# A change to a kernel

A Trainium2 kernel in raw Bass. Each change is traced through the code before it is run; then its result is given, and at the end why.

## The inputs

From the reference program:

~~~python
D_MODEL = 1024
BATCH = 1
SEQ = 1024
DEPTH = 1
MEM_LEN = 256
EPS = 1e-6
NEG = -1e30
MAX_POS_OFFSET = 4096
MLA_HEADS = 4
MLA_NOPE = 64
MLA_ROPE = 32
MLA_V = 64
MLA_Q_RANK = 192
MLA_KV_RANK = 128
MLA_OUT = MLA_HEADS * MLA_V
ROPE_THETA = 10000.0
LRU_WIDTH = 512
LRU_BLOCKS = 8
LRU_BLOCK = LRU_WIDTH // LRU_BLOCKS
CONV_W = 4
LRU_C = 8.0
DIFF_HEADS = 4
DIFF_DK = 32
DIFF_DV = 2 * DIFF_DK
DIFF_QK = DIFF_HEADS * 2 * DIFF_DK
DIFF_OUT = DIFF_HEADS * DIFF_DV
MIX_WIDTH = MLA_OUT + LRU_WIDTH + DIFF_OUT
IN_SPLITS = (
    MLA_Q_RANK,
    MLA_Q_RANK + MLA_KV_RANK,
    MLA_Q_RANK + MLA_KV_RANK + MLA_ROPE,
    MLA_Q_RANK + MLA_KV_RANK + MLA_ROPE + LRU_WIDTH,
    MLA_Q_RANK + MLA_KV_RANK + MLA_ROPE + 2 * LRU_WIDTH,
    MLA_Q_RANK + MLA_KV_RANK + MLA_ROPE + 2 * LRU_WIDTH + DIFF_QK,
    MLA_Q_RANK + MLA_KV_RANK + MLA_ROPE + 2 * LRU_WIDTH + 2 * DIFF_QK,
)
N_BUCKETS = 32
MAX_DIST = 128
CROSS_HEADS = 4
CROSS_DH = D_MODEL // CROSS_HEADS
~~~

The reference program's inputs, by name, type and shape:

~~~text
x: float32 [1, 1024, 1024]
mem: float32 [1, 256, 1024]
positions: int32 [1, 1024]
rel_bias: float32 [32, 4]
norm_mix: float32 [1, 1024]
w_in: float32 [1, 1024, 2144]
mla_q_norm: float32 [1, 192]
mla_w_uq: float32 [1, 192, 384]
mla_kv_norm: float32 [1, 128]
mla_w_ukv: float32 [1, 128, 512]
lru_conv_w: float32 [1, 4, 512]
lru_conv_b: float32 [1, 512]
lru_w_a: float32 [1, 8, 64, 64]
lru_b_a: float32 [1, 8, 64]
lru_w_x: float32 [1, 8, 64, 64]
lru_b_x: float32 [1, 8, 64]
lru_lambda: float32 [1, 512]
diff_lambda: float32 [1, 4, 32]
diff_norm: float32 [1, 64]
out_norm_mla: float32 [1, 256]
out_norm_lru: float32 [1, 512]
w_out: float32 [1, 1024, 1024]
norm_cross: float32 [1, 1024]
norm_mem: float32 [1, 1024]
w_cq: float32 [1, 1024, 1024]
w_ckv: float32 [1, 1024, 2048]
w_co: float32 [1, 1024, 1024]
norm_ffn: float32 [1, 1024]
peer_w_q: float32 [1, 1024, 1024]
peer_keys: float32 [1, 2, 128, 64]
peer_u: float32 [1, 16384, 1024]
peer_v: float32 [1, 16384, 1024]
norm_final: float32 [1024]
~~~

## The kernel

This version passes the check below. Parts that the changes do not touch are left out, as marked.

~~~python
import math
from contextlib import ExitStack
import concourse.bass as bass
import numpy as np
from concourse import mybir
F32 = mybir.dt.float32
I32 = mybir.dt.int32
U32 = mybir.dt.uint32
ALU = mybir.AluOpType
ACT = mybir.ActivationFunctionType
AX_X = mybir.AxisListType.X
P = 128
D = 1024
KT = D // P
SEQ = 1024
NB = SEQ // P
MEM = 256
MT = MEM // P
EPS = 1e-6
NEG = -1e30
MLA_H, NOPE, ROPE, MLA_V = 4, 64, 32, 64
Q_RANK, KV_RANK = 192, 128
MLA_SCALE = 1.0 / math.sqrt(NOPE + ROPE)
ROPE_THETA = 10000.0
LRU_W, LRU_G, CONV_W = 512, 64, 4
LT = LRU_W // P
DIFF_H, DK, DV = 4, 32, 64
DIFF_SCALE = 1.0 / math.sqrt(DK)
LAM_INIT = 0.8 - 0.6 * math.exp(-0.3 * 0)
CROSS_H = 4
CROSS_SCALE = 1.0 / math.sqrt(D // CROSS_H)
BUCKETS, MAX_DIST = 32, 128
HEADS, NKEYS, TOPK = 8, 128, 16
EXPERTS = HEADS * TOPK
HALF = 512
# ... lines 36 to 42 stand in the diff
BLOCK_SLICES = 2 * (IN_TILES + 4 * KT)
W_SHIFT = (-MEM_SLICES) % W_RING
BAND = 2 * SEQ - P
_COLS = [("mix", KT), ("cross", KT), ("mem", KT), ("ffn", KT), ("qn", 2), ("kvn", 1), ("yn", KT), ("conv_w", CONV_W * LT),
         ("conv_b", LT), ("gate_b", 2 * LT), ("lam", LT), ("freq", 1), ("sign", 1)]
COL, N_COLS = {}, 0
for _name, _n in _COLS:
    COL[_name] = N_COLS
    N_COLS += _n
def bucket_starts():
    exact = BUCKETS // 2
    out = [float(j) for j in range(1, exact + 1)]
    for j in range(1, BUCKETS - exact):
        out.append(float(math.ceil(exact * (MAX_DIST / exact) ** (j / (BUCKETS - exact)))))
    return out
TWO_PI_A = 6.28125
TWO_PI_B = float(np.float32(np.round((2 * math.pi - TWO_PI_A) * 2 ** 21) / 2 ** 21))
TWO_PI_C = 2 * math.pi - TWO_PI_A - TWO_PI_B
ROUND = 1.5 * 2.0 ** 23
PIECES = [("norm_mix", 1.5), ("project_0", 3.9), ("project_1", 5.9), ("project_2", 4.2), ("latents", 0.9),
          ("project_3", 4.2), ("project_4", 2.4), ("mla_up", 1.5), ("conv", 0.8), ("gates", 2.8), ("recur", 2.1),
          ("mla_0", 3.8), ("mla_1", 3.4), ("mla_2", 2.6), ("mla_3", 2.4), ("diff_0", 3.9), ("diff_1", 4.4),
          ("diff_2", 4.5), ("diff_3", 4.4), ("join", 1.4), ("mix_out", 8.9), ("norm_cross", 1.5), ("cross_q", 8.5),
          ("cross_scores", 0.8), ("cross_mix", 1.5), ("cross_out", 8.9), ("norm_ffn", 1.5), ("peer_q", 8.5),
          ("peer_scores", 1.5), ("top_0", 3.9), ("choose_0", 7.5), ("top_1", 5.0), ("choose_1", 9.0)]
FRONT_END = EXPERTS
def on_vector(j):
    return j % SHARE == SHARE - 1
def sum_index(j):
    return j - j // SHARE
def spans():
    total, done, out = sum(n for _, n in PIECES), 0, []
    for name, n in PIECES:
        out.append((name, FRONT_END * done / total, FRONT_END * (done + n) / total))
# ... lines 77 to 94 stand in the diff
        def pb(name, cols):
            return ctx.enter_context(nc.psum_tensor(name, [P, cols], F32))
# ... lines 97 to 103 stand in the diff
        cols = sb("cols", [P, N_COLS])
        ffn_row = sb("ffn_row", [P, D])
        wuq = sb("wuq", [P, 2, MLA_H * P])
        wukv = sb("wukv", [P, 2, MLA_H * NOPE])
        wgate = sb("wgate", [P, 2, LT, P])
        keys = sb("keys", [P, 2 * NKEYS])
        mem_k = sb("mem_k", [P, KT, MEM])
        mem_v = sb("mem_v", [P, MT, D])
        k_mla = sb("k_mla", [NOPE + ROPE, MLA_H, SEQ])
        v_mla = sb("v_mla", [P, NB, MLA_H * MLA_V])
        k_diff = sb("k_diff", [P, 2, SEQ])
        v_diff = sb("v_diff", [P, NB, DIFF_H * DV])
        x_next = sb("x_next", [P, D])
        x_cur = sb("x_cur", [P, D])
        h_cur = sb("h_cur", [P, D])
        xs = sb("xs", [P, D])
        hT = sb("hT", [P, KT, P])
        e0 = sb("e0", [P, D])
        e1 = sb("e1", [P, D])
        pT = sb("pT", [P, KT, P])
        bias_t = sb("bias_t", [P, 2, SEQ])
        x_in = bias_t[:, 1, :]
        feat_a = sb("feat_a", [P, KT * P])
        feat_b = sb("feat_b", [P, KT * P])
        conv_in = sb("conv_in", [P, LT, P + CONV_W - 1])
        rope_t = sb("rope_t", [NOPE + ROPE, 2, P])
        k_swap = sb("k_swap", [NOPE + ROPE, P])
        h_last = sb("h_last", [P, LT])
        small = sb("small", [P, 128])
        gates_c = sb("gates_c", [P, 2 * LT])
        lru_c = sb("lru_c", [P, 2 * LT])
        lam_t = sb("lam_t", [P, 8])
        pos_i = sb("pos_i", [P, NB], I32)
        pos_q = sb("pos_q", [P, NB])
# ... lines 138 to 145 stand in the diff
        coef = acts
        diag = sb("diag", [P, 4, P])
        out_stat = sb("out_stat", [P, 8])
        latent = feat_a[:, 0:3 * P].rearrange("p (a t) -> p a t", a=3)
        latent_n = feat_a[:, 3 * P:6 * P].rearrange("p (a t) -> p a t", a=3)
        q_diff = feat_a[:, 6 * P:8 * P].rearrange("p (a t) -> p a t", a=2)
        q_mla = feat_b[:, 0:4 * P].rearrange("p (a t) -> p a t", a=4)
        gelu_g = feat_b[:, 4 * P:8 * P].rearrange("p (a t) -> p a t", a=4)
        feat_q = feat_a[:, :].rearrange("p (a t) -> p a t", a=KT)
        cross_oT = feat_b[:, :].rearrange("p (a t) -> p a t", a=KT)
        lru_x = e0[:, 0:512].rearrange("p (a t) -> p a t", a=LT)
        lru_a = e0[:, 512:1024].rearrange("p (a t) -> p a t", a=LT)
        lru_t = e1[:, 0:512].rearrange("p (a t) -> p a t", a=LT)
        lru_i = e1[:, 512:1024].rearrange("p (a t) -> p a t", a=LT)
        table = dots[:, 0:BUCKETS * DIFF_H]
        steps_t = acts[:, 0:(BUCKETS - 1) * DIFF_H]
        top_v = feat_b[:, 0:256].rearrange("p (a k) -> p a k", k=TOPK)
        top_i = feat_b[:, 256:512].bitcast(U32).rearrange("p (a k) -> p a k", k=TOPK)
        top_f = feat_b[:, 512:768].rearrange("p (a k) -> p a k", k=TOPK)
        best_v = feat_b[:, 768:896].rearrange("p (a k) -> p a k", k=TOPK)
        best_i = feat_b[:, 896:1024].bitcast(U32).rearrange("p (a k) -> p a k", k=TOPK)
        pick = pT[:, 0:4, :]
        pick_i = pT[:, 4:6, :].bitcast(U32)
        ids_next, g_next = pT[:, 6, :].bitcast(U32), pT[:, 7, :]
        mem_t = rows[:, 14:16, :].rearrange("p a (k m) -> p (a k) m", m=MEM)
        near = SEQ - 2 * P
        band = [rows[:, 2 * h:2 * h + 2, :].rearrange("p a c -> p (a c)") for h in range(DIFF_H + 1)]
        ahead = rows[:, 13, :]
        gap, dist, hidden = ahead[:, 0:256], ahead[:, 256:512], ahead[:, 512:768]
        ps_sum = pb("ps_sum", D)
        ps_p = [pb("ps_p0", 512), pb("ps_p1", 512)]
        ps_s = pb("ps_s", D)
# ... lines 178 to 180 left out
        cols_in, rows_in, pos_in, mem_in = sem("cols_in"), sem("rows_in"), sem("pos_in"), sem("mem_in")
        consts_in = sem("consts_in")
        w_landed = [sem(f"w_landed{i}") for i in range(W_RING)]
        w_used = sem("w_used")
        consts_made = sem("consts_made")
        ones_made = sem("ones_made")
        ahead_made = sem("ahead_made")
        dve_step, act_step, pool_step = sem("dve_step"), sem("act_step"), sem("pool_step")
        band_step, near_step, any_step, top_step = (sem(n) for n in ("band_step", "near_step", "any_step", "top_step"))
        pre = {n: sem("pre_" + n) for n in
               ("square", "xs", "turned", "memT", "k_out", "v_out", "abs", "exp", "lamsum",
                "lamexp", "rope_arg", "rope_done", "rope_stored", "band", "stored", "flag", "steps", "gaps", "near")}
        x_landed, rope_landed = sem("x_landed"), sem("rope_landed")
        bias_landed, bias_used = [sem("bias_landed0"), sem("bias_landed1")], sem("bias_used")
        handed = sem("handed")
        squared, scaled, turned, hT_made = sem("squared"), sem("scaled"), sem("turned"), sem("hT_made")
        proj_out = [sem(f"proj_out{g}") for g in range(5)]
        lat_sq, lat_sum, lat_n = sem("lat_sq"), sem("lat_sum"), sem("lat_n")
        up_q, up_k, up_v, q_swap, q_nope, q_rope, k_rope, kv_out = (sem(n) for n in (
            "up_q", "up_k", "up_v", "q_swap", "q_nope", "q_rope", "k_rope", "kv_out"))
        conv_done, gate_ps, gate_out, decay_out, root_in, root_out = (sem(n) for n in (
            "conv_done", "gate_ps", "gate_out", "decay_out", "root_in", "root_out"))
        lru_sq, lru_sum, lru_done = sem("lru_sq"), sem("lru_sum"), sem("lru_done")
        s_ps, s_max, s_exp, w_done = sem("s_ps"), sem("s_max"), sem("s_exp"), sem("w_done")
        p_turned, pT_made, pv_ps = sem("p_turned"), sem("pT_made"), sem("pv_ps")
        y_made, y_turned, yT_made = sem("y_made"), sem("y_turned"), sem("yT_made")
        out_added = sem("out_added")
        q_out = sem("q_out")
        c_ps, c_max, c_exp, c_norm, c_turned, c_pT, co_ps, co_out = (sem(n) for n in (
            "c_ps", "c_max", "c_exp", "c_norm", "c_turned", "c_pT", "co_ps", "co_out"))
# ... lines 211 to 219 stand in the diff
        fin_sum, fin_sq, fin_made, fin_stored = sem("fin_sum"), sem("fin_sq"), sem("fin_made"), sem("fin_stored")
        class Steps:
            def __init__(self, semaphore):
                self.sem, self.origin, self.n = semaphore, 0, 0
            def start(self, origin):
                self.origin, self.n = origin, 0
            def note(self, ins):
                ins.then_inc(self.sem, 1)
                self.n += 1
            def settle(self, eng):
                eng.wait_ge(self.sem, self.origin + self.n)
            def run(self, eng, ins):
                self.note(ins)
                self.settle(eng)
        def ge(eng, semaphore, value):
            if isinstance(value, int) and value <= 0:
                return
            eng.wait_ge(semaphore, value)
# ... lines 238 to 243 left out
        class Pace:
            def __init__(self, position):
                self.position, self.at, self.bp = position, 0, None
                self.first = self.last = 0
            def start(self, bp):
                self.at, self.bp = 0, bp
            def to(self, r):
                if self.bp is not None:
                    for p in range(self.at, r):
                        self.position(self.bp, p)
# ... lines 254 to 262 left out
        def counter(eng, name):
            reg = eng.alloc_register(name)
            eng.reg_mov(reg, 0)
            return reg
        wide = [NB]
        def key_tiles(b):
            return 2 if isinstance(b, int) else wide[0]
        def wait_more(eng, semaphore, waited, n):
            eng.wait_ge(semaphore, eng.snap(waited) + n)
            eng.reg_add(waited, waited, n)
        block = ctx.enter_context(nc.Block())
        @block.sync
        def _(sp):
            def load_w(i, n):
                slot = (i + W_SHIFT) % W_RING if isinstance(n, int) and n < MEM_SLICES else (i - MEM_SLICES) % W_RING
                ge(sp, w_used, n - W_RING + 1)
# ... lines 279 to 284 left out
            sp.dma_start(rows[:, 11, :].bitcast(I32), positions.partition_broadcast(P)).then_inc(pos_in, 16)
            sp.dma_start(pos_i[:, :], pos_cols).then_inc(pos_in, 16)
            sp.dma_start(table[:, :], rel_bias.partition_broadcast(P)).then_inc(rows_in, 16)
            sp.dma_start(g_cur[:, 0:4 * DK], diff_lambda.partition_broadcast(P)).then_inc(rows_in, 16)
# ... lines 289 to 303 left out
            def store_mask():
# ... lines 305 to 311 left out
                with sp.Else():
                    for reg, value in ((row_at, 0), (col_at, 0), (row_step, P), (col_step, 0)):
                        sp.reg_mov(reg, value)
                    with sp.Fori(0, NB) as b:
                        for h in range(DIFF_H + 1):
                            sp.wait_ge(ones_made, 1)
                            sp.wait_ge(pre["band"], b * (DIFF_H + 1) + (h + 1))
                            sp.dma_start(bias_d[h, bass.ds(b * P, P), 0:SEQ], rows[:, h, :]).then_inc(pre["stored"], 16)
                    sp.wait_ge(pre["stored"], 16 * NB * (DIFF_H + 1))
                sp.nop()
            def store_band(h, n):
                sp.dma_start(bias_d[h, 0:P, :], rows[:, 2 * h:2 * h + 2, :].rearrange("p a c -> p (a c)")[:, 0:BAND])\
                  .then_inc(pre["stored"], 16)
                sp.wait_ge(pre["stored"], 16 * n)
            def store_biases():
# ... lines 327 to 331 left out
                with sp.Else():
                    sp.nop()
                sp.nop()
# ... lines 335 to 337 left out
            def load_bias(b, h):
                turn = (h + 1) % (DIFF_H + 1)
                at, left = sp.snap(row_at, min_val=0, max_val=SEQ - P), sp.snap(col_at, min_val=0, max_val=SEQ - P)
# ... lines 341 to 343 left out
                else:
                    ge(sp, bias_used, b * (DIFF_H + 1) + max(turn - 1, 0))
                sp.dma_start(bias_t[:, turn % 2, :], bias_d[h, bass.ds(at, P), bass.ds(left, SEQ)]).then_inc(bias_landed[turn % 2], 16)
# ... lines 347 to 349 left out
            def load_x(b):
# ... lines 351 to 353 left out
                ge(sp, bias_used, b * (DIFF_H + 1) - 1)
                sp.dma_start(x_in[:, :], x[bass.ds(b * P, P), :]).then_inc(x_landed, 16)
            def load_rope(b):
                sp.wait_ge(ones_made, 1)
                ge(sp, q_rope, b)
                ge(sp, k_rope, b)
                sp.dma_start(rope_t[NOPE:NOPE + ROPE, :, :],
                             rope_d[:, :, bass.ds(b * P, P)].rearrange("c r t -> r c t")).then_inc(rope_landed, 16)
# ... lines 362 to 391 left out
            def load_gain(b):
                sp.wait_ge(ones_made, 1)
                sp.wait_ge(ids_handed, 2 * b + 2)
                sp.dma_start(e1[:, :], final_gain.partition_broadcast(P)).then_inc(gain_landed, 16)
            pace = Pace(None)
            pace.run(front, 0)
            with sp.Fori(1, NB) as b:
                pace.run(front, b)
                load_gain(b)
            sp.wait_ge(fin_stored, 16 * NB)
        @block.gpsimd
        def _(pool):
            pool.memset(ident[:, :], 0.0).then_inc(pool_step, 1)
            pool.iota(iota_i[:, :], [[1, TOPK]], base=0, channel_multiplier=0).then_inc(consts_made, 1)
            pool.iota(rows[:, 13, :].bitcast(I32), [[1, SEQ]], base=0, channel_multiplier=-1).then_inc(consts_made, 1)
            pool.wait_ge(pool_step, 1)
            pool.affine_select(out=ident[:, :], in_=ident[:, :], compare_op=ALU.not_equal, fill=1.0, base=0,
# ... lines 409 to 442 stand in the diff
                wait()
                for j, start in enumerate(bucket_starts()):
                    for m, h in zip(mask, heads):
                        add(pool.tensor_scalar(m, dist, start, steps_t[:, j * DIFF_H + h:j * DIFF_H + h + 1], ALU.is_ge, ALU.mult))
                    wait()
                    for m, d in zip(mask, dst):
                        add(pool.tensor_tensor(d, d, m, ALU.add))
                    wait()
            pool.wait_ge(consts_made, 3)
            pool.tensor_copy(ahead, ahead.bitcast(I32)).then_inc(ahead_made, 1)
            pool.wait_ge(ahead_made, 1)
            pool.wait_ge(pre["steps"], 1)
            pool.wait_ge(pre["flag"], 1)
            jumps = pool.alloc_register("jumps_pool")
            pool.reg_load(jumps, flag[0:1, 0:1])
            with pool.If_eq(jumps, 0):
                band_steps = Steps(band_step)
                mask = [rows[:, 10, h * 256:(h + 1) * 256] for h in range(DIFF_H)]
# ... lines 461 to 468 left out
                pool.nop().then_inc(pre["gaps"], 1)
# ... lines 470 to 478 left out
            with pool.Else():
                dist_any, hidden_any = rows[:, 5, :], rows[:, 11, :]
                mask = [rows[:, 6 + h, :] for h in range(DIFF_H)]
                tiles = [rows[:, h, :] for h in range(DIFF_H + 1)]
                first_ahead, own = lam_t[:, 6:7], lam_t[:, 7:8]
                any_waited, noted = counter(pool, "any_waited"), [0]
# ... lines 485 to 490 left out
                stored_waited = counter(pool, "stored_waited")
# ... lines 492 to 494 left out
                with pool.Fori(0, NB) as b:
                    add(pool.tensor_copy(own, pos_q[:, bass.ds(b, 1)]))
                    wait()
                    add(pool.tensor_scalar(dist_any, rows[:, 12, :], own, -1.0, ALU.subtract, ALU.mult))
                    wait()
                    add(pool.tensor_scalar(dist_any, dist_any, 0.0, None, ALU.max))
                    add(pool.memset(tiles[DIFF_H], 0.0))
                    wait()
                    bias_of(add, wait, dist_any, mask, tiles[0:DIFF_H], range(DIFF_H))
                    add(pool.tensor_scalar(hidden_any, ahead, first_ahead, NEG, ALU.is_gt, ALU.mult))
                    wait()
                    add(pool.tensor_scalar(first_ahead, first_ahead, float(P), None, ALU.add))
                    wait()
                    for h in range(DIFF_H + 1):
                        pool.tensor_tensor(tiles[h], tiles[h], hidden_any, ALU.add).then_inc(pre["band"], 1)
                    wait_more(pool, pre["stored"], stored_waited, 16 * (DIFF_H + 1))
# ... lines 511 to 524 stand in the diff
        def _(pe):
            def mem_slice(i):
                slot = (i + W_SHIFT) % W_RING
                before = sum(1 for j in range(i) if (j + W_SHIFT) % W_RING == slot)
                pe.wait_ge(w_landed[slot], 16 * (before + 1))
                return w_ring[:, slot, :]
            uses0 = [sum(1 for j in range(MEM_SLICES) if (j + W_SHIFT) % W_RING == s) for s in range(W_RING)]
            def block_slice(b, i):
                slot = i % W_RING
                pe.wait_ge(w_landed[slot], 16 * (BLOCK_SLICES // W_RING) * b + 16 * (uses0[slot] + i // W_RING + 1))
                return w_ring[:, slot, :]
            pe.wait_ge(consts_made, 3)
            for t in range(MT):
                pe.wait_ge(pre["xs"], t + 1)
                for g in range(2):
                    if t:
                        pe.wait_ge(pre["memT"], 2 * (t - 1) + g + 1)
# ... lines 542 to 545 left out
            for f in range(KT):
                if f >= 4 and f % 2 == 0:
                    pe.wait_ge(pre["k_out"], f // 2 - 1)
                for half in range(2):
                    w = mem_slice(2 * f + half).rearrange("p (k c) -> p k c", k=4)
                    for k in range(4):
                        kt = 4 * half + k
# ... lines 553 to 571 left out
            def col_tile(b, i, dst):
                for half in range(2):
                    w = block_slice(b, 2 * i + half).rearrange("p (k c) -> p k c", k=4)
                    for k in range(4):
                        kt = 4 * half + k
                        ins = pe.matmul(dst, w[:, k, :], hT[:, kt, :], start=(kt == 0), stop=(kt == KT - 1))
                    ins.then_inc(w_used, 1)
            def project(b, g, first, n):
# ... lines 580 to 583 left out
                for i in range(n):
# ... lines 585 to 588 left out
                    else:
                        for half in range(2):
                            w = block_slice(b, 2 * (first + i) + half).rearrange("p (k c) -> p k c", k=4)
                            for k in range(4):
                                kt = 4 * half + k
# ... lines 594 to 638 left out
            def scores(b, n):
                ge(pe, s_max, 12 * b + n)
                for c0, c1 in key_spans(b):
                    if n < MLA_H:
                        ins = pe.matmul(ps_s[:, c0:c1], q_mla[0:NOPE + ROPE, n, :], k_mla[:, n, c0:c1], start=True, stop=True)
                    else:
                        half = n - MLA_H
                        r = DK * (half % 4)
                        ins = pe.matmul(ps_s[:, c0:c1], q_diff[r:r + DK, half // 4, :], k_diff[r:r + DK, half // 4, c0:c1],
# ... lines 648 to 735 left out
                        ins = pe.matmul(ps_s[:, h * 2 * NKEYS:(h + 1) * 2 * NKEYS], feat_q[:, 4 * g + h, :], keys[:, :],
                                        start=True, stop=True)
                    ins.then_inc(k_ps, 1)
            front = {
                "norm_mix": lambda b: turn_x(b, 0), "latents": latents, "mla_up": mla_up, "gates": gates, "recur": recur,
                "join": join, "mix_out": mix_out, "norm_cross": lambda b: turn_x(b, 1),
                "cross_q": lambda b: queries(b, 0, 25), "cross_scores": cross_scores, "cross_mix": cross_mix,
                "cross_out": cross_out, "norm_ffn": lambda b: turn_x(b, 2), "peer_q": lambda b: queries(b, 1, 41),
                "peer_scores": peer_scores,
            }
            for g, (first, n) in enumerate([(0, 3), (3, 4), (7, 4), (11, 4), (15, 2)]):
                front[f"project_{g}"] = lambda b, g=g, first=first, n=n: project(b, g, first, n)
            for h in range(4):
                front[f"mla_{h}"] = lambda b, h=h: mla(b, h)
                front[f"diff_{h}"] = lambda b, h=h: diff(b, h)
            def add_row(bp, p):
                j = p - SUM_LAG
# ... lines 753 to 759 stand in the diff
                        ins = pe.matmul(ps_sum[:, c * 512:(c + 1) * 512], diag[:, n % 4, :], v_rows[:, j % G_RING, c * 512:(c + 1) * 512],
                                        start=(n == 0), stop=(n == SUM_ROWS - 1), skip_group_check=True)
                    ins.then_inc(v_used, 1)
            pace = Pace(add_row)
            pe.nop().then_inc(v_used, SUM_SLOTS)
            pe.wait_ge(consts_in, 80)
            pe.wait_ge(ones_made, 1)
            pace.run(front, 0)
            for first, last, wide[0] in LOOPS:
                with pe.Fori(first, last) as b:
                    pace.start(b - 1)
                    pace.run(front, b)
                    pace.to(END)
            pace.start(NB - 1)
            pace.to(END)
        @block.scalar
        def _(act):
            def copy(dst, src, scale=1.0):
                return act.activation(dst, src, ACT.Copy, scale=scale)
            def square_x(b, n):
                if n == 0:
                    act.wait_ge(x_landed, 16 * b + 16)
                    ge(act, handed, b)
# ... lines 783 to 799 left out
            for c in range(2):
# ... lines 801 to 804 left out
                if c == 0:
                    act.nop().then_inc(pre["rope_done"], 1)
# ... lines 807 to 820 left out
            def project_1(b):
# ... lines 822 to 824 left out
                copy(k_diff[:, :, bass.ds(b * P, P)], ps_p[1][:, 2 * P:4 * P].rearrange("p (a t) -> p a t", a=2)).then_inc(proj_out[1], 1)
# ... lines 826 to 833 left out
            def project_4(b):
                pace.part(1)
                act.wait_ge(w_used, products(b, 34))
                copy(v_diff[:, bass.ds(b, 1), :].rearrange("p a c -> p (a c)"), ps_p[0][:, 0:2 * P]).then_inc(proj_out[4], 1)
            def mla_up(b):
# ... lines 839 to 842 left out
                copy(k_mla[0:NOPE, :, bass.ds(b * P, P)], ps_p[0][0:NOPE, :].rearrange("p (a t) -> p a t", a=MLA_H)).then_inc(kv_out, 1)
                act.wait_ge(up_v, b + 1)
                copy(v_mla[:, bass.ds(b, 1), :].rearrange("p a c -> p (a c)"), ps_t[1][:, 0:MLA_H * MLA_V]).then_inc(kv_out, 1)
# ... lines 846 to 906 left out
                for g in range(2):
                    act.wait_ge(k_ps, 2 * b + g + 1)
                    copy((e0, e1)[g][:, :], ps_s[:, :]).then_inc(k_out, 1)
            def choose(b):
                pace.part(0.5)
                act.wait_ge(g_arg, b + 1)
                act.activation(g_next[:, :], g_next[:, :], ACT.Exp).then_inc(g_exp, 1)
            front = {
                "norm_mix": lambda b: None if isinstance(b, int) else square_x(b, 0), "project_0": project_0, "project_1": project_1, "project_2": project_2,
                "project_3": project_3, "project_4": project_4, "mla_up": mla_up, "gates": gates,
                "norm_cross": lambda b: square_x(b, 1), "cross_q": lambda b: queries(b, 0), "cross_scores": cross_scores,
                "cross_mix": cross_mix, "norm_ffn": lambda b: square_x(b, 2), "peer_q": lambda b: queries(b, 1),
                "peer_scores": peer_scores, "choose_1": choose,
            }
            for h in range(4):
                front[f"mla_{h}"] = lambda b, h=h: mla(b, h)
                front[f"diff_{h}"] = lambda b, h=h: diff(b, h)
# ... lines 924 to 930 stand in the diff
                    n = sum_index(j)
                    if j % STEP == 0:
                        act.wait_ge(coef_made, bp * STEPS + (j // STEP + 1))
                    act.wait_ge(v_used, bp * SUM_ROWS + (n + SUM_SLOTS - 3))
                    act.activation(diag[:, n % 4, :], ident[:, :], ACT.Copy, scale=coef[:, j:j + 1]).then_inc(diag_made, 1)
            def finish(bp):
                act.wait_ge(fin_sum, bp + 1)
                act.activation(e0[:, :], x_cur[:, :], ACT.Square, accum_out=out_stat[:, 0:1]).then_inc(fin_sq, 1)
                act.wait_ge(ones_made, 1)
                act.wait_ge(fin_made, bp + 1)
                act.dma_start(out[bass.ds(bp * P, P), :], x_cur[:, :]).then_inc(fin_stored, 16)
            pace = Pace(position)
            pace.run(front, 0)
            for first, last, wide[0] in LOOPS:
                with act.Fori(first, last) as b:
                    pace.start(b - 1)
                    pace.run(front, b)
                    pace.to(END)
                    finish(b - 1)
            pace.start(NB - 1)
            pace.to(END)
            finish(NB - 1)
        @block.vector
        def _(dve):
            steps = Steps(dve_step)
            scores_waited, keys_waited, top_waited = (counter(dve, n) for n in ("scores_waited", "keys_waited", "top_waited"))
# ... lines 957 to 967 left out
            for t in range(MT):
                dve.wait_ge(pre["square"], t + 1)
                run(dve.tensor_scalar(small[:, 2:3], small[:, t:t + 1], 1.0 / D, EPS, ALU.mult, ALU.add))
# ... lines 971 to 988 left out
            pos_k = rows[:, 11, :]
            run(dve.tensor_copy(pos_q[:, :], pos_i[:, :]))
            run(dve.tensor_copy(rows[:, 12, :], pos_k.bitcast(I32)))
            pos_k = rows[:, 12, :]
            run(dve.tensor_tensor(rows[:, 11, 0:SEQ - 1], pos_k[:, 1:], pos_k[:, 0:SEQ - 1], ALU.subtract))
            run(dve.tensor_scalar(rows[:, 11, 0:SEQ - 1], rows[:, 11, 0:SEQ - 1], 1.0, None, ALU.not_equal))
            run(dve.tensor_reduce(small[:, 5:6], rows[:, 11, 0:SEQ - 1], AX_X, ALU.max))
            run(dve.tensor_copy(flag[:, :], small[:, 5:6]))
            dve.nop().then_inc(pre["flag"], 1)
            r = slice(NOPE, NOPE + ROPE)
            angle, turns = rows[r, 11, :], e0[r, :]
            run(dve.tensor_scalar(angle, pos_k[r, :], cols[r, COL["freq"]:COL["freq"] + 1], None, ALU.mult))
            for c, t in enumerate((x_cur[r, :], h_cur[r, :])):
# ... lines 1002 to 1009 left out
                pi = float(np.nextafter(np.float32(math.pi), np.float32(0)))
                run(dve.tensor_scalar(t, t, pi, -pi, ALU.min, ALU.max))
                dve.nop().then_inc(pre["rope_arg"], 1)
# ... lines 1013 to 1033 left out
            def near_biases(heads):
# ... lines 1035 to 1049 left out
                with dve.Else():
                    dve.nop()
                dve.nop()
            def scale_x(b, n):
                pace.part(0.3)
                dve.wait_ge(squared, 3 * b + n + 1)
                run(dve.tensor_scalar(small[:, 4:5], small[:, n:n + 1], 1.0 / D, EPS, ALU.mult, ALU.add))
# ... lines 1057 to 1086 left out
            def mla_up(b):
# ... lines 1088 to 1091 left out
                dve.tensor_tensor(k_mla[rr, :, bass.ds(b * P, P)], bc(pT[rr, 3:4, :], [ROPE, MLA_H, P]),
# ... lines 1093 to 1147 left out
            def mla(b, h):
# ... lines 1149 to 1154 left out
                if h == MLA_H - 2:
                    dve.nop().then_inc(bias_used, 1)
            def diff(b, h):
# ... lines 1158 to 1165 left out
                dve.nop().then_inc(bias_used, 1)
# ... lines 1167 to 1237 left out
            def choose(b, g):
# ... lines 1239 to 1257 left out
                run(dve.tensor_copy(pick[:, 0:2, c4], pick_i[:, :, c4]))
                for c in range(2):
                    pace.part(0.5 + 0.25 * c)
                    place = pick[:, c, c4].rearrange("p (h k) -> p h k", h=4)
                    found = pick[:, 2 + c, c4].rearrange("p (h k) -> p h k", h=4)
                    run(dve.tensor_tensor(pairs, bc(place.unsqueeze(3), wide_shape),
                                          bc(iota_f[:, :].unsqueeze(1).unsqueeze(1), wide_shape), ALU.is_equal))
                    pace.part(0.58 + 0.25 * c)
                    run(dve.tensor_tensor(pairs, pairs, bc(tf[:, hs, c, :].unsqueeze(2), wide_shape), ALU.mult))
                    pace.part(0.66 + 0.25 * c)
                    run(dve.tensor_reduce(found, pairs, AX_X, ALU.add))
                run(dve.scalar_tensor_tensor(ids_next[:, c4], pick[:, 2, c4], float(NKEYS), pick[:, 3, c4], ALU.mult, ALU.add))
                if g == 0:
                    hand_first_ids(b)
                    return
                dve.wait_ge(g_exp, b + 1)
                run(dve.tensor_reduce(small[:, 106:106 + HEADS], g3, AX_X, ALU.add))
# ... lines 1275 to 1297 stand in the diff
                "recur": recur, "join": join, "mix_out": lambda b: add_out(b, 34), "norm_cross": lambda b: norm(b, 1, "cross"),
                "cross_scores": cross_scores, "cross_mix": cross_mix, "cross_out": lambda b: add_out(b, 66),
                "norm_ffn": lambda b: norm(b, 2, "ffn"), "top_0": lambda b: top(b, 0), "top_1": lambda b: top(b, 1),
                "choose_0": lambda b: choose(b, 0), "choose_1": lambda b: choose(b, 1),
            }
            for h in range(4):
# ... lines 1304 to 1310 stand in the diff
                if EARLY <= p < EXPERTS:
                    multiply_row(bp, p)
                if EXPERTS <= p < EXPERTS + EARLY and not isinstance(bp, int):
# ... lines 1314 to 1320 stand in the diff
                       .then_inc(v_added, 1)
                done = p - GATE_LAG
                if done >= STEP and done % STEP == 0 and done <= EXPERTS:
                    s = done // STEP - 1
                    dve.wait_ge(acts_made, bp * STEPS + s + 1)
                    a = slice(s * STEP, (s + 1) * STEP)
                    dve.tensor_tensor(coef[:, a], g_cur[:, a], acts[:, a], ALU.mult).then_inc(coef_made, 1)
            def finish(bp):
                dve.wait_ge(v_used, bp * SUM_ROWS + (SUM_ROWS + SUM_SLOTS))
                dve.wait_ge(v_added, bp * (EXPERTS // SHARE) + (EXPERTS + G_RING) // SHARE)
                dve.tensor_tensor(x_cur[:, :], x_cur[:, :], ps_sum[:, :], ALU.add).then_inc(fin_sum, 1)
                dve.wait_ge(fin_sq, bp + 1)
                run(dve.tensor_scalar(out_stat[:, 1:2], out_stat[:, 0:1], 1.0 / D, EPS, ALU.mult, ALU.add))
                rsqrt(out_stat[:, 2:3], out_stat[:, 1:2], out_stat[:, 3:4])
                dve.wait_ge(gain_landed, 16 * bp + (0 if isinstance(bp, int) else 16))
                dve.scalar_tensor_tensor(x_cur[:, :], x_cur[:, :], out_stat[:, 2:3], e1[:, :], ALU.mult, ALU.mult)\
# ... lines 1337 to 1343 stand in the diff
            scale_x(0, 0)
            scale_steps += steps.n
            near_biases(range(VECTOR_HEADS - 1))
            prologue_steps = steps.n - scale_steps
            pace.run(front, 0)
            hand_ids(0)
            for p in range(EARLY):
                multiply_row(0, p)
            hand_over(0)
            first_steps = steps.n - prologue_steps
            finish_steps = 12
            for first, last, wide[0] in LOOPS:
                with dve.Fori(first, last) as b:
                    steps.start(b * (first_steps + finish_steps) + (prologue_steps - finish_steps))
                    pace.start(b - 1)
                    pace.run(front, b)
                    hand_ids(b)
# ... lines 1361 to 1364 left out
            pace.start(NB - 1)
            steps.start(prologue_steps + NB * first_steps + (NB - 1) * finish_steps)
            pace.to(END)
            finish(NB - 1)
def kernel(x, mem, positions, rel_bias, norm_mix, w_in, mla_q_norm, mla_w_uq, mla_kv_norm, mla_w_ukv, lru_conv_w, lru_conv_b,
           lru_w_a, lru_b_a, lru_w_x, lru_b_x, lru_lambda, diff_lambda, diff_norm, out_norm_mla, out_norm_lru, w_out,
           norm_cross, norm_mem, w_cq, w_ckv, w_co, norm_ffn, peer_w_q, peer_keys, peer_u, peer_v, norm_final):
    import concourse.bacc as bacc
    from concourse.bass_utils import run_bass_kernel_spmd
    A = np.asarray
    def column_slices(w):
        n = w.shape[1] // P
        return w.reshape(2, 4, P, n, P).transpose(3, 0, 2, 1, 4).reshape(2 * n, P, HALF)
    def row_slices(w):
        return w.reshape(KT, P, 2, HALF).transpose(2, 0, 1, 3).reshape(2 * KT, P, HALF)
    def swapped(w):
        return np.concatenate([w[..., ROPE // 2:], w[..., :ROPE // 2]], axis=-1)
    w = A(w_in)[0]
    at = np.cumsum([0, Q_RANK, KV_RANK, ROPE, LRU_W, LRU_W, 256, 256, 256])
    c_q, c_kv, k_r, x_l, g_l, q_d, k_d, v_d = (w[:, at[i]:at[i + 1]] for i in range(8))
    w_in_own = np.concatenate([c_q, k_r, swapped(k_r), c_kv, q_d, k_d, x_l, g_l, v_d], axis=1)
    ckv = A(w_ckv)[0]
    wstream = np.concatenate([column_slices(ckv[:, :D]), row_slices(ckv[:, D:]), column_slices(w_in_own), row_slices(A(w_out)[0]),
                              column_slices(A(w_cq)[0]), row_slices(A(w_co)[0]), column_slices(A(peer_w_q)[0])])
    columns = np.zeros((P, N_COLS), np.float32)
    def put(name, a, rows=P):
        a = A(a).reshape(-1, rows).T
        columns[0:rows, COL[name]:COL[name] + a.shape[1]] = a
# ... lines 1393 to 1395 left out
    columns[:, COL["qn"]] = A(mla_q_norm)[0, 0:P]
    columns[0:Q_RANK - P, COL["qn"] + 1] = A(mla_q_norm)[0, P:]
    dn = A(diff_norm)[0]
    put("yn", np.concatenate([A(out_norm_mla)[0], A(out_norm_lru)[0], dn, dn, dn, dn]))
    put("gate_b", np.concatenate([A(lru_b_a).reshape(-1), A(lru_b_x).reshape(-1)]))
    freq = np.float32(ROPE_THETA) ** (-np.arange(0, ROPE, 2, dtype=np.float32) / np.float32(ROPE))
    columns[NOPE:NOPE + ROPE, COL["freq"]] = np.concatenate([freq, freq])
    columns[NOPE:NOPE + ROPE, COL["sign"]] = np.repeat(np.float32([-1, 1]), ROPE // 2)
    uq = A(mla_w_uq)[0].reshape(Q_RANK, MLA_H, NOPE + ROPE)
    uq = np.concatenate([uq, swapped(uq[:, :, NOPE:])], axis=2).reshape(Q_RANK, MLA_H * P)
    w_uq = np.zeros((P, 2, MLA_H * P), np.float32)
    w_uq[:, 0] = uq[0:P]
    w_uq[0:Q_RANK - P, 1] = uq[P:]
    ukv = A(mla_w_ukv)[0].reshape(KV_RANK, MLA_H, 2, NOPE)
    w_ukv = ukv.transpose(0, 2, 1, 3).reshape(KV_RANK, 2, MLA_H * NOPE)
    w_gates = np.zeros((P, 2, LT, P), np.float32)
    for a, g in enumerate((A(lru_w_a)[0], A(lru_w_x)[0])):
        for i in range(LRU_W // LRU_G):
            r = (i % 2) * LRU_G
            w_gates[r:r + LRU_G, a, i // 2, r:r + LRU_G] = g[i]
    pk = A(peer_keys)[0]
    keys_t = np.zeros((P, 2 * NKEYS), np.float32)
    keys_t[0:64, 0:NKEYS] = pk[0].T
    keys_t[64:128, NKEYS:] = pk[1].T
    ins = {
# ... lines 1421 to 1428 stand in the diff
    aps = {k: nc.dram_tensor("in_" + k, v.shape, mybir.dt.from_np(v.dtype), kind="ExternalInput").ap() for k, v in ins.items()}
    out = nc.dram_tensor("out", (SEQ, D), F32, kind="ExternalOutput").ap()
    program(nc, *aps.values(), out)
    r = run_bass_kernel_spmd(nc, [{"in_" + k: v for k, v in ins.items()}], core_ids=[0])
    return r.results[0]["out"].reshape(1, SEQ, D)
~~~

## The check

Each version is built for the chip and then run in the instruction-level simulator with its race detector on. The run must end, and the outputs must be finite and agree with the reference within bounds. A version can fail by a data race, a semaphore race, a deadlock, NaN or inf, wrong values, a read of memory that it has not written, or a refusal by the build. The simulator fills memory that was never written with NaN and refuses most reads of bytes that still belong to an earlier tile. The race detector takes semaphore waits and drains, with what follows from them, as order. Queue order serves between TensorE's matmuls and transposes, except in the row-tile case below; on another engine it does not order a compute instruction's write after an earlier compute instruction's read, whatever the distance. It also counts as data races, when nothing orders them, two engines on one PSUM bank and 32-partition quadrant, reads included; two matmuls from different row tiles of one tiling mode into one bank and quadrant; and two Pool instructions in which different Q7 cores both read or both write the same 16 partitions, the cores being counted from each operand's start partition. A wait on an engine's compute instruction covers its earlier compute instructions. Most reads of SBUF or PSUM bytes last written under another tensor's name are refused, padding included.

## Change 1, to the kernel above

~~~diff
--- before.py
+++ after.py
@@ -36,7 +36,7 @@
 VECTOR_HEADS = 3
 W_RING = 7
 G_RING = 8
-STEP = 8
+STEP = 2
 STEPS = EXPERTS // STEP
 IN_TILES = 17
 MEM_SLICES = 4 * KT
@@ -77,18 +77,17 @@
         done += n
     return out
 LOOPS = [(1, 4, 4), (4, 6, 6), (6, NB, NB)]
-GATE_LAG = 1
-DIAG_LAG = STEP + 2
-SUM_LAG = STEP + 3
-GATHER_LAG = STEP + 4
+GATE_LAG = 0
+DIAG_LAG = STEP
+SUM_LAG = STEP + 1
 SHARE = 8
 SUM_ROWS = EXPERTS - EXPERTS // SHARE
 SUM_SLOTS = G_RING - G_RING // SHARE
 FIRST = EXPERTS // 2
-EARLY = G_RING
+EARLY = SUM_LAG
 END = EXPERTS + SUM_LAG
 def program(nc, x, wstream, columns, w_uq, w_ukv, w_gates, keys_t, ffn_gain, final_gain, mem, positions, pos_cols,
-            rel_bias, diff_lambda, peer_u, peer_v, out):
+            rel_bias, diff_lambda, peer_uv, out):
     with ExitStack() as ctx:
         def sb(name, shape, dt=F32):
             return ctx.enter_context(nc.sbuf_tensor(name, shape, dt))
@@ -97,7 +96,8 @@
         def sem(name):
             return ctx.enter_context(nc.semaphore(name))
         rows = sb("rows", [P, 2 * G_RING, D])
-        u_rows, v_rows = rows[:, 0:G_RING, :], rows[:, G_RING:2 * G_RING, :]
+        uv_rows = rows[:, :, :].rearrange("p (s c) d -> p s (c d)", c=2)
+        u_rows, v_rows = uv_rows[:, :, 0:D], uv_rows[:, :, D:2 * D]
         w_ring = sb("w_ring", [P, W_RING, HALF])
         ident = sb("ident", [P, P])
         ones = sb("ones", [P, P])
@@ -138,8 +138,7 @@
         flag = sb("flag", [P, 1], I32)
         iota_i = sb("iota_i", [P, TOPK], I32)
         iota_f = sb("iota_f", [P, TOPK])
-        ids_u = sb("ids_u", [P, EXPERTS], U32)
-        ids_v = sb("ids_v", [P, EXPERTS], U32)
+        ids = sb("ids", [P, EXPERTS], U32)
         g_cur = sb("g_cur", [P, EXPERTS])
         dots = sb("dots", [P, EXPERTS])
         acts = sb("acts", [P, EXPERTS])
@@ -211,9 +210,8 @@
         k_ps, k_out = sem("key_ps"), sem("key_out")
         g_arg, g_exp = sem("g_arg"), sem("g_exp")
         x_copied, gain_landed = sem("x_copied"), sem("gain_landed")
-        x_handed, ids_handed, v_ids_handed = sem("x_handed"), sem("ids_handed"), sem("v_ids_handed")
-        u_landed = [sem(f"u_landed{i}") for i in range(G_RING)]
-        v_landed = [sem(f"v_landed{i}") for i in range(G_RING)]
+        x_handed, ids_handed = sem("x_handed"), sem("ids_handed")
+        landed = [sem(f"landed{i}") for i in range(G_RING)]
         u_used, v_used = sem("u_used"), sem("v_used")
         v_added = sem("v_added")
         acts_made, coef_made, diag_made = sem("acts_made"), sem("coef_made"), sem("diag_made")
@@ -409,34 +407,19 @@
                                pattern=[[-1, P]], channel_multiplier=1).then_inc(consts_made, 1)
             for t in (k_mla, v_mla, k_diff, v_diff, conv_in, h_last):
                 pool.memset(t[tuple(slice(None) for _ in t.shape)], 0.0).then_inc(consts_made, 1)
-            u_waited, v_waited, v_added_waited, ids_waited, v_ids_waited = (counter(pool, n) for n in (
-                "u_waited", "v_waited", "v_added_waited", "ids_waited", "v_ids_waited"))
-            def gather_u(j):
-                wait_more(pool, u_used, u_waited, 1)
-                pool.indirect_dma_start(u_rows[:, j % G_RING, :], None, peer_u,
-                                        bass.IndirectOffsetOnAxis(ap=ids_u[:, j:j + 1], axis=0)).then_inc(u_landed[j % G_RING], 16)
-            def gather_v(j):
+            v_waited, v_added_waited, ids_waited = (counter(pool, n) for n in ("v_waited", "v_added_waited", "ids_waited"))
+            def gather(j):
                 if on_vector(j):
                     wait_more(pool, v_added, v_added_waited, 1)
                 else:
                     wait_more(pool, v_used, v_waited, 1)
-                pool.indirect_dma_start(v_rows[:, j % G_RING, :], None, peer_v,
-                                        bass.IndirectOffsetOnAxis(ap=ids_v[:, j:j + 1], axis=0)).then_inc(v_landed[j % G_RING], 16)
-            def retrieve(more):
-                wait_more(pool, ids_handed, ids_waited, 1)
-                for i in range(G_RING, EXPERTS):
-                    gather_u(i)
-                    if i == GATHER_LAG:
-                        wait_more(pool, v_ids_handed, v_ids_waited, 1)
-                    if i >= GATHER_LAG:
-                        gather_v(i - GATHER_LAG)
-                for j in range(EXPERTS - GATHER_LAG, EXPERTS):
-                    k = j - (EXPERTS - GATHER_LAG)
-                    if more and k == 0:
-                        wait_more(pool, ids_handed, ids_waited, 1)
-                    if more and k < G_RING:
-                        gather_u(k)
-                    gather_v(j)
+                pool.indirect_dma_start(uv_rows[:, j % G_RING, :], None, peer_uv,
+                                        bass.IndirectOffsetOnAxis(ap=ids[:, j:j + 1], axis=0)).then_inc(landed[j % G_RING], 16)
+            def retrieve(b):
+                for half in range(2):
+                    wait_more(pool, ids_handed, ids_waited, 1)
+                    for j in range(half * FIRST, (half + 1) * FIRST):
+                        gather(j)
             def bias_of(add, wait, dist, mask, dst, heads):
                 for d, h in zip(dst, heads):
                     add(pool.tensor_scalar(d, dist, 0.0, table[:, h:h + 1], ALU.mult, ALU.add))
@@ -511,14 +494,9 @@
             pool.nop()
             pool.wait_ge(pre["rope_done"], 2)
             pool.wait_ge(pre["v_out"], 4)
-            wait_more(pool, ids_handed, ids_waited, 1)
-            for k in range(G_RING):
-                gather_u(k)
-            with pool.Fori(0, NB - 1):
-                retrieve(True)
-            retrieve(False)
-            u_last, v_last, v_added_last = pool.snap(u_waited), pool.snap(v_waited), pool.snap(v_added_waited)
-            pool.wait_ge(u_used, u_last)
+            with pool.Fori(0, NB) as b:
+                retrieve(b)
+            v_last, v_added_last = pool.snap(v_waited), pool.snap(v_added_waited)
             pool.wait_ge(v_used, v_last)
             pool.wait_ge(v_added, v_added_last)
         @block.tensor
@@ -753,7 +731,7 @@
                 if j >= 0 and not on_vector(j):
                     n = sum_index(j)
                     pe.wait_ge(diag_made, bp * SUM_ROWS + n + 1)
-                    pe.wait_ge(v_landed[j % G_RING], bp * (16 * EXPERTS // G_RING) + 16 * (j // G_RING + 1))
+                    pe.wait_ge(landed[j % G_RING], bp * (16 * EXPERTS // G_RING) + 16 * (j // G_RING + 1))
                     if j == 0:
                         ge(pe, fin_sum, bp)
                     for c in range(2):
@@ -924,7 +902,7 @@
             def position(bp, p):
                 if p % STEP == STEP - 1 and p < EXPERTS:
                     s = p // STEP
-                    act.wait_ge(u_used, bp * EXPERTS + (G_RING + (s + 1) * STEP))
+                    act.wait_ge(u_used, bp * EXPERTS + (s + 1) * STEP)
                     act.activation(acts[:, s * STEP:(s + 1) * STEP], dots[:, s * STEP:(s + 1) * STEP], ACT.Gelu).then_inc(acts_made, 1)
                 j = p - DIAG_LAG
                 if 0 <= j < EXPERTS and not on_vector(j):
@@ -1275,23 +1253,20 @@
                 run(dve.reciprocal(small[:, 114:114 + HEADS], small[:, 106:106 + HEADS]))
                 run(dve.tensor_tensor(g3, g3, bc(small[:, 114:114 + HEADS].unsqueeze(2), [P, HEADS, TOPK]), ALU.mult))
             def hand_first_ids(b):
-                dve.tensor_copy(ids_u[:, 0:FIRST], ids_next[:, 0:FIRST]).then_inc(ids_handed, 1)
+                dve.tensor_copy(ids[:, 0:FIRST], ids_next[:, 0:FIRST]).then_inc(ids_handed, 1)
             def hand_ids(b):
                 if isinstance(b, int):
                     dve.wait_ge(pre["rope_stored"], 32)
-                dve.wait_ge(u_used, b * EXPERTS + G_RING)
-                dve.tensor_copy(ids_u[:, FIRST:], ids_next[:, FIRST:]).then_inc(ids_handed, 1)
+                ge(dve, u_used, b * EXPERTS)
+                dve.tensor_copy(ids[:, FIRST:], ids_next[:, FIRST:]).then_inc(ids_handed, 1)
                 dve.tensor_tensor(h_cur[:, :], xs[:, :], ffn_row[:, :], ALU.mult).then_inc(handed, 1)
                 dve.wait_ge(handed, b + 1)
             def hand_over(b):
-                dve.wait_ge(v_used, b * SUM_ROWS + SUM_SLOTS)
-                dve.tensor_copy(ids_v[:, :], ids_next[:, :]).then_inc(v_ids_handed, 1)
                 ge(dve, coef_made, b * STEPS)
                 steps.note(dve.tensor_copy(g_cur[:, :], g_next[:, :]))
                 ge(dve, fin_stored, 16 * b)
                 dve.tensor_copy(x_cur[:, :], x_next[:, :]).then_inc(x_handed, 1)
                 dve.wait_ge(x_handed, b + 1)
-                dve.wait_ge(v_ids_handed, b + 1)
                 steps.settle(dve)
             front = {
                 "norm_mix": lambda b: norm(b, 0, "mix"), "latents": latents, "mla_up": mla_up, "conv": conv, "gates": gates,
@@ -1304,7 +1279,7 @@
                 front[f"mla_{h}"] = lambda b, h=h: mla(b, h)
                 front[f"diff_{h}"] = lambda b, h=h: diff(b, h)
             def multiply_row(bp, p):
-                dve.wait_ge(u_landed[p % G_RING], bp * (16 * EXPERTS // G_RING) + 16 * (p // G_RING + 1))
+                dve.wait_ge(landed[p % G_RING], bp * (16 * EXPERTS // G_RING) + 16 * (p // G_RING + 1))
                 row = u_rows[:, p % G_RING, :]
                 dve.tensor_tensor_reduce(row, row, h_cur[:, :], 1.0, 0.0, ALU.mult, ALU.add, dots[:, p:p + 1]).then_inc(u_used, 1)
             def position(bp, p):
@@ -1314,7 +1289,6 @@
                     multiply_row(bp + 1, p - EXPERTS)
                 j = p - SUM_LAG
                 if j >= 0 and on_vector(j):
-                    dve.wait_ge(v_landed[j % G_RING], bp * (16 * EXPERTS // G_RING) + 16 * (j // G_RING + 1))
                     dve.wait_ge(v_added, bp * (EXPERTS // SHARE) + (j + G_RING) // SHARE)
                     dve.wait_ge(coef_made, bp * STEPS + (j // STEP + 1))
                     dve.scalar_tensor_tensor(x_cur[:, :], v_rows[:, j % G_RING, :], coef[:, j:j + 1], x_cur[:, :], ALU.mult, ALU.add)\
@@ -1337,7 +1311,6 @@
                    .then_inc(fin_made, 1)
             dve.wait_ge(consts_in, 80)
             dve.wait_ge(consts_made, 9)
-            dve.nop().then_inc(u_used, G_RING)
             dve.nop().then_inc(v_added, G_RING // SHARE)
             pace = Pace(position)
             scale_steps = -steps.n
@@ -1421,8 +1394,8 @@
         "x": A(x)[0], "wstream": wstream, "columns": columns, "w_uq": w_uq, "w_ukv": w_ukv, "w_gates": w_gates, "keys_t": keys_t,
         "ffn_gain": A(norm_ffn)[0], "final_gain": A(norm_final), "mem": A(mem)[0], "positions": A(positions)[0],
         "pos_cols": A(positions)[0].reshape(NB, P).T,
-        "rel_bias": A(rel_bias).reshape(-1), "diff_lambda": A(diff_lambda)[0].reshape(-1), "peer_u": A(peer_u)[0],
-        "peer_v": A(peer_v)[0],
+        "rel_bias": A(rel_bias).reshape(-1), "diff_lambda": A(diff_lambda)[0].reshape(-1),
+        "peer_uv": np.concatenate([A(peer_u)[0], A(peer_v)[0]], axis=1),
     }
     ins = {k: np.ascontiguousarray(v) for k, v in ins.items()}
     nc = bacc.Bacc("TRN2", target_bir_lowering=False, num_devices=1)
~~~

### Trace

1. The diff, hunk by hunk.
- `STEP` 8→2, so `STEPS` becomes 64.
- `GATE_LAG` 0, `DIAG_LAG` 2, `SUM_LAG` 3, `EARLY` 3, `END` 131; `GATHER_LAG` is gone. `peer_uv` replaces two inputs.
- `rows` is viewed as 8 slots of 2·D floats: u first, v second.
- One `ids` tile replaces two.
- One `landed` list replaces two; `v_ids_handed` goes.
- Pool: one `gather(j)`, no `u_used` wait, `retrieve(b)` in two halves, one `Fori(0, NB)`.
- PE: waits `landed`.
- ACT: the gelu wait loses `+G_RING`.
- DVE: `hand_first_ids` and `hand_ids` use `ids`; `hand_over` loses its `ids_v` copy; `multiply_row` uses `landed`; the vector sum drops its landed wait; the `u_used` seed nop goes.
- Host: u and v are concatenated on axis 1.

2. Shapes. `rows` is [P,16,1024]; `"p (s c) d -> p s (c d)"` with c=2 gives [P,8,2048], contiguous. A `peer_uv` row is 1024+1024 floats, matching `uv_rows[:, j % G_RING, :]`. The `ins` order ends `diff_lambda, peer_uv`, as `program` takes it. The gather still issues from Pool, where the Trainium skill's DMA page puts indirect transfers. SBUF shrinks by one `ids` tile. Legal.

3. Does a gather overwrite a u row that the multiply still uses, now that no `u_used` wait stands before it? The multiply writes slot j in place. The next gather there waits on `v_used` or `v_added`. PE row j waits `diag_made`, which follows ACT's `coef_made` wait, which follows DVE's `acts_made` wait, which follows ACT's `u_used` wait. For a vector row, `v_added` comes from an instruction behind a `coef_made` wait. Either way the multiply is complete before the slot is released.

4. Release counts. `v_used` starts at 7. j=0..6 wait for 1..7. j=7 waits `v_added` ≥ 1, seeded at 1. j=8 is the eighth PE row and waits `v_used` ≥ 8, so sum row 0 has ended: slot 0. j=15 waits `v_added` ≥ 2, so row 7 has ended. Across a block, row 0 of b waits for row 120 of b−1. The last wait is 8·112=896 against a final 903. Counts agree.

5. `landed`. Block bp, row j: `bp*256 + 16*(j//8+1)`; slot 0, j=0 gives 16; j=120 gives 256; block 1, j=0 gives 272. Can two transfers on one slot's semaphore be in flight? The later one is issued only after the release in step 4, which follows the DVE wait for the earlier one and, for a PE row, the PE wait too. No ambiguous increment exists.

6. Vector sum without its landed wait: row j is summed at p=j+3 on DVE, after `multiply_row(j)` on DVE waited for that same transfer, which now carries both halves. For j=127 of the last block the multiply is at p=127 and the sum at p=130. Closed.

7. `ids` overwrite. `hand_first_ids(b)` writes columns 0..63 while block b−1 is being retrieved. `PIECES` add to 128, so `choose_0` spans 106.5 to 114; DVE has by then multiplied past row 63 and waited for every one of those gathers. Columns 64.. are written in `hand_ids` after `ge(dve, u_used, b * EXPERTS)`: block 0 makes 3 early plus 125 multiplies, so 128 stands at b=1. At b=0 `ge` returns for zero. Pool takes one `ids_handed` per half; SP's `2 * b + 2` still means the second. The removed `v_ids_handed` wait protected only the removed copy; `dve.wait_ge(handed, b + 1)` covers both remaining copies' reads of `ids_next`.

8. First gathers now reach rows 8..15 at `choose_0(0)`, earlier than before. Who still uses them? `mem_t` is rows 14 and 15; Pool waits `pre["v_out"]` ≥ 4, the last evacuation. Row 11's rope angle: Pool waits `pre["rope_done"]` ≥ 2, behind DVE's `rope_arg`. Band 4, rows 8 and 9, is stored and waited by SP with `pre["stored"]` before its bias is loaded, and DVE consumes that bias in `mla` before `choose_0`. DVE's own reads of rows 12 and 13 precede the `ids_handed` increment on DVE, and a wait on it covers them. Pool's reads in the Else branch are covered by the `stored` wait. The If branch's last lines are left out; DVE's consumption of the biases orders those made from them.

9. Pipeline with STEP=2. ACT at p=2s+1 does gelu s, waiting `u_used` ≥ 2s+2: DVE's multiply at the same p. DVE at p=2s+2 does coef s, waiting ACT at p−1. ACT's diag for j=2s is at p=2s+2 and waits that coef; j=2s+1 follows. `if j % STEP == 0` sits inside the non-vector branch, but an even j is never 7 mod 8, so the wait is never skipped. PE sums at p=j+3. Last: coef 63 at p=128, diag 126 at 128, sums 126 and 127 at 129 and 130, within `END` 131.

10. Block turn. Early multiplies of rows 0..2 fall at p=128..130, needing gathers behind sums 120..122 at p=123..125: no cycle. `dots[:, 0:3]` is overwritten after DVE's `acts_made` waits, so the gelu reads have ended. Gelu over `acts[:, 0:2]` in the next block follows ACT's `v_used` waits, which cover the old diag reads, and `u_used`, which covers DVE's vector reads. The diag ring: n waits `n + 4`, that is n−3 sums done, so row n−4 is finished.

11. Does the tighter lag make a cycle with the front? A multiply at p now needs PE's position p−5, where the old Pool order gave about p−10; DVE's coef needs ACT p−1. In `choose_1`, ACT stops at part 0.5 (about 123) before the exp, and DVE waits `g_exp` after about 0.91 (127): ACT needs only what DVE reaches before that. A multiply at 126 needs PE at 121, ACT at 120 and DVE at 120. The bodies of `queries`, `mla` and `cross_mix` and their inner `pace.part` calls are left out, so a cycle there cannot be shown.

12. `first_steps` is counted from the trace; `hand_over` still notes one step and `finish` is untouched, so 12 stands. `x_cur` sums are ordered by `v_added`; row 7 waits `bp*16+1`, all of the earlier ones.

13. Forecast. The riskiest new access is the gather over u rows without a `u_used` wait, closed by the `v_used`/`v_added` chain of step 3. No printed fault remains. What is left is a possible deadlock from shorter lags in unprinted bodies. A pass is forecast.

Verdict before the run: it passes the check (chance of passing: 71 in 100).

### Result

The version passed the check.

## Why change 1 passed

A near version deadlocked:

~~~text
DeadlockException: Deadlock detected!
simulate(): machine quiescent with 7 timeline(s) still parked — deadlock:
  Core 0: ACT waits for DVE, DVE waits for ACT.
  The program has branches, so an instruction said to be still to come may never run.
  Core 0: ACT is stuck at I-8931 (Activation, kernel.py:906): u_used (Sem213) is 131 and must be >= 132. DVE I-20398 (ISA, kernel.py:1284) adds 1 on each pass of its loop, and DVE is stuck in that loop at I-14107; 488 more instructions would add to it.
[cut]
~~~

From that version to this one:

~~~diff
--- before.py
+++ after.py
@@ -85,5 +85,5 @@
 SUM_SLOTS = G_RING - G_RING // SHARE
 FIRST = EXPERTS // 2
-EARLY = G_RING
+EARLY = SUM_LAG
 END = EXPERTS + SUM_LAG
 def program(nc, x, wstream, columns, w_uq, w_ukv, w_gates, keys_t, ffn_gain, final_gain, mem, positions, pos_cols,
~~~

The fragile place is the block turn. `multiply_row` runs in two windows: `EARLY <= p < EXPERTS` for the current block, and `EXPERTS <= p < EXPERTS + EARLY` for the next block's first rows. The walk ends at `pace.to(END)` with `END = EXPERTS + SUM_LAG`, so it has only SUM_LAG tail positions. The rule, from the code: the tail must hold all EARLY rows, because the next walk, which itself starts at p = 0, multiplies its own rows only from `p = EARLY`.

With `EARLY = SUM_LAG` = 3, positions 128 to 130 multiply rows 0 to 2 and the next walk multiplies from row 3, which gives 128 increments of `u_used` per block.

The near version kept `EARLY = G_RING` = 8 with `END` = 131. Block 0 made 8 multiplies in the prologue and 120 in its walk, and the tail added 3: 131, the value in the message. Rows 3 to 7 of block 1 fall in neither window. ACT's second gelu there, at p = 3, needs 128 + 4 = 132, the other number in the message. DVE likely stands at p = 4 on `acts_made`, which ACT raises only after that gelu; the message says each waits for the other but does not print DVE's wait. Before the change SUM_LAG was 11, so `END` = 139 held all eight early rows.

On a chip. No chip run of this version is shown, and a pass in the simulator leaves that open.

The trace in hindsight. The forecast was right. Step 7 decided it, with 3 early plus 125 multiplies making 128, helped by step 10, which puts rows 0 to 2 at p = 128 to 130. Neither says that EARLY is tied to END, and step 13 names another access as the riskiest. Steps 8 and 11 rested partly on left-out lines: the end of the band branch and the front bodies with their `pace.part` calls. The pass settles step 11's doubt about a cycle from the shorter lags, in the simulator only.

To carry over. When a change shortens the lag that sets where a software pipeline's walk ends, check that rows done early for the next block still fit in the remaining tail positions, and recount the increments per block across the turn.
